# A change to a kernel

A Trainium2 kernel in raw Bass. Each change is traced through the code before it is run; then its result is given, and at the end why.

## The inputs

From the reference program:

~~~python
D_MODEL = 1024
BATCH = 1
SEQ = 512
DEPTH = 1
CTX_LEN = 256
GRID_W = 64
RET_HEADS = 8
RET_DK = 64
RET_DV = 64
QK_WIDTH = RET_HEADS * RET_DK
RET_WIDTH = RET_HEADS * RET_DV
RET_CHUNK = 128
ROPE_PAIRS_PER_AXIS = RET_DK // 4
ROPE_BASE = 10000.0
FNET_GROUPS = 4
FNET_GROUP_DIM = 128
FNET_WIDTH = FNET_GROUPS * FNET_GROUP_DIM
MIX_WIDTH = RET_WIDTH + FNET_WIDTH
Q_OFF = 0
K_OFF = Q_OFF + QK_WIDTH
V_OFF = K_OFF + QK_WIDTH
G_OFF = V_OFF + RET_WIDTH
F_OFF = G_OFF + RET_WIDTH
IN_WIDTH = F_OFF + FNET_WIDTH
PEER_HEADS = 8
PEER_D_KEY = 256
PEER_N_KEYS = 128
PEER_N_EXPERTS = PEER_N_KEYS * PEER_N_KEYS
PEER_TOPK = 16
PEER_BLOCK = 128
N_MOD = 6
EPS = 1e-6
kernel_name = 'hybrid_retention_fnet_peer_dit_layer'
_drawn_inputs = setup_inputs
def setup_inputs(seed: int = 0) -> dict:
    key = jax.random.key(seed)
    ks = jax.random.split(key, 24)
    f32 = jnp.float32
    def nrm(k, shape, scale):
        return jax.random.normal(k, shape, f32) * scale
    def gain(k, shape):
        return 1.0 + 0.05 * jax.random.normal(k, shape, f32)
    base_decay = -(5.0 + jnp.arange(RET_HEADS, dtype=f32)) * np.float32(np.log(2.0))
    return {
        'x': nrm(ks[0], (BATCH, SEQ, D_MODEL), 1.0),
        'c': nrm(ks[1], (BATCH, D_MODEL), 1.0),
        'ctx': nrm(ks[2], (BATCH, CTX_LEN, D_MODEL), 1.0),
        'c_ctx': nrm(ks[3], (D_MODEL,), 1.0),
        'w_ada': nrm(ks[4], (DEPTH, D_MODEL, N_MOD * D_MODEL), 0.5 * D_MODEL ** -0.5),
        'b_ada': nrm(ks[5], (DEPTH, N_MOD * D_MODEL), 0.01),
        'norm_pre_mix': gain(ks[6], (DEPTH, D_MODEL)),
        'norm_post_mix': gain(ks[7], (DEPTH, D_MODEL)),
        'w_in': nrm(ks[8], (DEPTH, D_MODEL, IN_WIDTH), D_MODEL ** -0.5),
        'ret_decay_fwd': base_decay[None, :] + nrm(ks[9], (DEPTH, RET_HEADS), 0.05),
        'ret_decay_bwd': base_decay[None, :] + nrm(ks[10], (DEPTH, RET_HEADS), 0.05),
        'ret_norm_gain': gain(ks[11], (DEPTH, RET_WIDTH)),
        'w_out': nrm(ks[12], (DEPTH, MIX_WIDTH, D_MODEL), MIX_WIDTH ** -0.5),
        'norm_pre_ffn': gain(ks[13], (DEPTH, D_MODEL)),
        'norm_post_ffn': gain(ks[14], (DEPTH, D_MODEL)),
        'peer_w_query': nrm(ks[15], (DEPTH, D_MODEL, PEER_HEADS * PEER_D_KEY), D_MODEL ** -0.5),
        'peer_sub_keys_1': nrm(ks[16], (DEPTH, PEER_N_KEYS, PEER_D_KEY // 2), (PEER_D_KEY // 2) ** -0.5),
        'peer_sub_keys_2': nrm(ks[17], (DEPTH, PEER_N_KEYS, PEER_D_KEY // 2), (PEER_D_KEY // 2) ** -0.5),
        'peer_u': nrm(ks[18], (DEPTH, PEER_N_EXPERTS, D_MODEL), D_MODEL ** -0.5),
        'peer_v': nrm(ks[19], (DEPTH, PEER_N_EXPERTS, D_MODEL), D_MODEL ** -0.5),
    }
def setup_inputs(seed=0):
    import zlib
    import numpy as np
    out = dict(_drawn_inputs(seed))
    spreads = {}
    factors = {'norm_post_ffn': 3.984}
    for name, (base, spread) in spreads.items():
        noise = np.random.default_rng([zlib.crc32(name.encode()), seed]).standard_normal(out[name].shape)
        drawn = base * np.exp(spread * noise) if base else spread * noise
        out[name] = jnp.asarray(drawn.astype(out[name].dtype))
    for name, factor in factors.items():
        out[name] = (out[name] * factor).astype(out[name].dtype)
    return out
~~~

## The kernel

This version passes the check below. Parts that the changes do not touch are left out, as marked.

~~~python
from contextlib import ExitStack
import math
import numpy as np
import concourse.bass as bass
from concourse import mybir
F32 = mybir.dt.float32
F32R = mybir.dt.float32r
U32 = mybir.dt.uint32
F16 = mybir.dt.float16
ALU = mybir.AluOpType
ACT = mybir.ActivationFunctionType
AX = mybir.AxisListType.X
P = 128
D = 1024
KC = D // P
N = 512
TB = N // P
NCTX = 256
CB = NCTX // P
GRID_W = 64
HEADS = 8
# ... lines 22 to 29 left out
PICKS = PH * TOPK
KEYS = 128
EB = 128
# ... lines 33 to 42 stand in the diff
X_BANKS = (2, 3, 4, 5, 6, 7, 2, 3)
X_EARLY = 6
ACT_COLUMNS = (2, 4, 6)
# ... lines 46 to 67 left out
G_EARLY = 9
# ... lines 69 to 99 left out
def gathers_at():
# ... lines 101 to 103 left out
    first = []
# ... lines 105 to 109 left out
C_C, C_BADA, C_NPM, C_NPF, C_POST, C_RET, C_DECP, C_DECH, C_END = 0, 16, 64, 72, 80, 96, 100, 108, 124
ROPE_KINDS = 6
# ... lines 112 to 117 left out
def plan_units():
    units = []
    for piece in (1, 2, 4, 0, 3):
        units += [("in", piece * W512, j) for j in range(4)]
# ... lines 122 to 128 stand in the diff
    es = ExitStack()
    with es:
        def sem(name):
            return es.enter_context(nc.semaphore(name))
        base = 16896
        K = 1024
        rA = base
        rC = rA + 32 * K
        rH = rC + 16 * K
        rD = rH + 8 * K
        rE = rD + 16 * K
        rJ = rE + 32 * K
        rF = rJ + 16 * K
        rG = rF + 16 * K
        rB = rG + 16 * K
        rI = rB + 16 * K
        rS = rI + 16 * K
        small_at = [rS]
        def at(name, offset, shape, dt=F32):
            return nc.alloc_sbuf_tensor_at(name, [P] + shape, dt, offset=offset)
        def small(name, shape, dt=F32):
            size = 4 * int(np.prod(shape))
            t = at(name, small_at[0], shape, dt)
            small_at[0] += -(-size // 64) * 64
            assert small_at[0] <= 229344
            return t
        hT_hi = at("hT_hi", rA, [KC, N], F32R)
        hT_lo = at("hT_lo", rA + 16 * K, [KC, N], F32R)
        q_dec = at("q_dec", rF, [2, 2, N])
        dec_rows = at("dec_rows", rJ + 12 * K, [PAIRS, 2, P])
        ck_w = [at("ck_w_fwd", rB + 12 * K, [CB, W512]), at("ck_w_bwd", rJ + 8 * K, [CB, W512])]
        k_w = [at("k_w_fwd", rB, [TB - 1, W512]), at("k_w_bwd", rB + 6 * K, [TB - 1, W512])]
        state = [at("state_fwd", rE + 16 * K, [TB, PAIRS, P]), at("state_bwd", rE + 24 * K, [TB, PAIRS, P])]
        xs = at("xs", rC, [TB, D])
        tab_raw = at("tab_raw", rC, [T_END])
# ... lines 164 to 177 stand in the diff
        cxT = at("cxT", rB + 8 * K, [KC, NCTX])
        gate = at("gate", rH, [TB, W512])
        gg_mix = at("gg_mix", rA + 24 * K, [D])
        gg_last = at("gg_last", rH + 4 * K, [D])
        raw = at("raw", rD, [RAW, D])
# ... lines 183 to 185 left out
        rows = [at(f"rows{i}", row_at[i], [D]) for i in range(G_EARLY)]
# ... lines 187 to 195 left out
        cx = at("cx", rJ + 8 * K, [CB, D])
# ... lines 197 to 211 left out
        cT_hi = at("cT_hi", rB, [KC, NCTX], F32R)
        cT_lo = at("cT_lo", rB + 8 * K, [KC, NCTX], F32R)
# ... lines 214 to 237 left out
        grp_w = at("grp_w", rF + 24 * K, [BUFS, CHUNKS, GRP, CHUNK])
        x2_back = at("x2_back", rI, [TB, D])
        fin = at("fin", rA, [TB, D])
        fin_sq = at("fin_sq", rD, [D])
        colp = small("colp", [C_END])
# ... lines 243 to 256 stand in the diff
        lg = small("lg", [24])
        lgt = small("lgt", [6, 24])
        ck_pos = small("ck_pos", [2, CB])
        ck_dec = small("ck_dec", [2, CB, HEADS])
        delta = small("delta", [P])
# ... lines 262 to 269 left out
        low_bits = small("low_bits", [1], U32)
        cp = small("cp", [PICKS], U32)
        sm = small("sm", [TB * PH])
        ids = small("ids", [PICKS], U32)
        sp_w = small("sp_w", [PICKS])
# ... lines 275 to 299 stand in the diff
        xn_done = sem("xn_done")
        tr_done, full_done, full_hi, full_lo = sem("tr_done"), sem("full_done"), sem("full_hi"), sem("full_lo")
        proj_taken, f_rest, rope_step = sem("proj_taken"), sem("f_rest"), sem("rope_step")
        turned = sem("turned")
        dft_r, dft_l = sem("dft_r"), sem("dft_l")
        qk_tr, qk_taken = sem("qk_tr"), sem("qk_taken")
        dft1_done, y_r, y_l, dft2_done, four_r, four_l = (
            sem("dft1_done"), sem("y_r"), sem("y_l"), sem("dft2_done"), sem("four_r"), sem("four_l"))
# ... lines 308 to 341 left out
        def unit_src(n):
            kind, c0, j = units[n]
            src = dram_k[kind].rearrange("(c p) n -> p c n", p=P)
# ... lines 345 to 371 left out
        def _(sp):
            def load_unit(n):
# ... lines 374 to 384 stand in the diff
                    sp.wait_ge(dft2_done, GROUPS)
                    sp.dma_start(x2[:], x.rearrange("(b p) d -> p b d", p=P)).then_inc(x_again, 16)
                if n == RAW:
                    sp.dma_start(rope_sb[:], rope).then_inc(tail_in, 16)
                    sp.dma_start(keys_sb[:], keys).then_inc(tail_in, 16)
                load_unit(n)
            sp.wait_ge(xn_done, 10)
            sp.dma_start(x2_dram.rearrange("(b p) d -> p b d", p=P), x2[:]).then_inc(x2_out, 16)
            def load_u(b):
                if b >= U_RING:
                    sp.wait_ge(u_lo, b - U_RING + 1)
# ... lines 396 to 443 left out
        def _(pool):
# ... lines 445 to 465 left out
            pool.memset(row_start[:, 0:1], 0.0).then_inc(iotas, 1)
            for i0, i1, at0, width in ((1, 4, 16, 8), (4, 8, 40, 4), (8, 16, 56, 1)):
# ... lines 468 to 475 stand in the diff
                pool.dma_start(part_w[u % PART_RING][:], w_ada[kc * P:(kc + 1) * P, (2 + g) * D:(3 + g) * D],
                               ).then_inc(part_in[u % PART_RING], 16)
# ... lines 478 to 480 left out
            def rest(b):
                pool.wait_ge(u_hi, b + 1)
                pool.tensor_tensor(ws_lo[b % 2][:], blk_raw[b % U_RING][:], ws_hi[b % 2][:].bitcast(F32),
                                   ALU.subtract).then_inc(u_lo, 1)
# ... lines 485 to 503 left out
        def _(act):
            act.dma_start(colp[:], cols).then_inc(cols_in, 16)
            act.dma_start(ident[:], ident_in).then_inc(ident_ld, 16)
            act.wait_ge(cols_in, 16)
# ... lines 508 to 560 stand in the diff
                    act.wait_ge(*unit_used(s - 2))
                elif s >= SPLIT:
                    act.wait_ge(*unit_used(s - SPLIT))
                act.activation(ws_hi[slot(s)][:], raw[:, n % RAW, :], ACT.Copy).then_inc(split_hi, 1)
            def take_piece(p):
# ... lines 566 to 568 left out
                for tb in (2, 3, 0, 1) if p == 2 else range(TB):
                    src = ps[:, x_banks[p][tb], :]
                    dst = [k_sb[:, tb, :], v_sb[:, tb, :], (low if tb < 2 else up_hi)[:, tb % 2, :], q_sb[:, tb, :]][p]
                    act.activation(dst, src, ACT.Copy).then_inc(proj_taken, 1)
                for cb in range(CB if p < 2 else 0):
# ... lines 574 to 597 stand in the diff
                    act.activation(lgt[:, 0, :], colp[:, C_DECP:C_END], ACT.Exp).then_inc(lg_act, 1)
                if p == 1:
# ... lines 600 to 602 left out
                    act.activation(tab_hi[:], tab_raw[:], ACT.Copy).then_inc(dft_r, 1)
                if p == 3:
# ... lines 605 to 609 left out
                    act.wait_ge(part_done, parts)
# ... lines 611 to 625 left out
            def round_y(g):
                for t in range(2):
# ... lines 628 to 630 left out
                    act.activation(y_hi[:, g % 2, t, 0:FT], ps[:, 2 * g + t, 0:FT], ACT.Copy).then_inc(y_r, 1)
            def round_four(g):
                act.wait_ge(dft2_done, g + 1)
                act.activation(four_hi[:, g, 0:HALF], ps[:, 2 * g, 0:HALF], ACT.Copy)
                act.activation(four_hi[:, g, HALF:N], ps[:, 2 * g, N - 1:HALF - 1:-1], ACT.Copy).then_inc(four_r, 1)
# ... lines 636 to 638 left out
            round_y(2)
            round_four(1)
# ... lines 641 to 647 stand in the diff
                act.activation(ret_sq[:, c2 % 2, :], ps[:, 2 * c2 + 1, :], ACT.Square).then_inc(rsq_done, 1)
            def root_ret(c2):
                act.wait_ge(rms_done, c2 + 1)
                act.activation(ret_rs[:, c2, :], ret_rs[:, c2, :], ACT.Sqrt).then_inc(rrt_done, 1)
            def round_ret(c2):
                act.wait_ge(mixr_done, c2 + 1)
                act.activation(ret_hi[:, c2, :], mix_r[:, c2, :], ACT.Copy).then_inc(ret_r, 1)
            def take_gain(i):
                act.wait_ge(gg_sum, i + 1)
                act.activation((gg_last if i // 2 else gg_mix)[:, i % 2 * 512:i % 2 * 512 + 512], ps[:, GAIN_BANKS[i], :],
# ... lines 658 to 672 stand in the diff
            round_ret(0)
            round_ret(1)
            round_unit(23)
# ... lines 676 to 680 left out
            def square_y(tb, h):
# ... lines 682 to 684 left out
                act.activation(junk2[:, 0, 0:512], ps[:, 2 * tb + h, :], ACT.Square,
                               accum_out=ss[:, 2 * tb + h:2 * tb + h + 1]).then_inc(ysq_done, 1)
# ... lines 687 to 689 left out
            def square_x(tb):
                for h in range(2):
# ... lines 692 to 694 left out
                    act.activation(junk2[:, 1, 0:512], x2[:, tb, h * 512:h * 512 + 512], ACT.Square,
                                   accum_out=ss[:, 8 + 2 * tb + h:9 + 2 * tb + h]).then_inc(xsq_done, 1)
            def root_x(tb):
                act.wait_ge(xms_done, tb + 1)
                act.activation(rs[:, 4 + tb:5 + tb], rs[:, 4 + tb:5 + tb], ACT.Sqrt, scale=1.0 / D).then_inc(xrt_done, 1)
            for tb in range(TB):
# ... lines 701 to 703 left out
                if tb >= 2:
                    round_unit(26 + tb)
                square_x(tb)
                root_x(tb)
            take_gain(2)
            take_gain(3)
            round_unit(30)
            for m in range(KC):
                if m in ACT_COLUMNS:
                    act.wait_ge(tr_done, 2 * KC + m + 1)
                    for dst in (full2[:, m, :], hT_hi[:, m, :]):
                        last = act.activation(dst, ps[:, X_BANKS[m], :], ACT.Identity, bias=mod2[:, 1, m:m + 1],
                                              scale=mod2_a[:, m:m + 1])
                    last.then_inc(full_hi, 1)
                else:
                    act.wait_ge(full_done, full_count(m))
                    act.activation(hT_hi[:, m, :], full2[:, m, :], ACT.Copy).then_inc(full_hi, 1)
            def take_q(m):
# ... lines 722 to 724 left out
                act.activation(q_t[:, m % 2, :], ps[:, Q_BANKS[m % 2], :], ACT.Copy).then_inc(q_taken, 1)
# ... lines 726 to 756 left out
            def take_w(q):
# ... lines 758 to 761 left out
                for r in range(2):
                    t0 = TOK_STEP * k + 4 * r
                    src = ps[:, 2 + r, :].rearrange("p (t b) -> p b t", t=4)
# ... lines 765 to 800 left out
            for b in range(EB):
# ... lines 802 to 806 left out
                if b % GRP == 0 and b // GRP + BUFS - 1 < GROUPS_V:
                    if b // GRP + BUFS - 1 == GROUPS_V - 1:
                        for half in range(2):
                            act.wait_ge(g_out[half], 16 * (EB // 2))
                    load_group(b // GRP + BUFS - 1)
            act.wait_ge(v_lo, EB)
            for i, tb in enumerate(FIN_ORDER):
                for h in range(2):
# ... lines 815 to 819 left out
                    act.activation(fin_sq[:, 0:512], ps[:, 2 * tb + h, :], ACT.Square,
                                   accum_out=ss[:, 2 * tb + h:2 * tb + h + 1]).then_inc(ysq_done, 1)
                act.wait_ge(yms_done, TB + i + 1)
# ... lines 823 to 840 stand in the diff
                dve.reciprocal(rs[:, first:first + count], rs[:, first:first + count]).then_inc(rs_done, 1)
                dve.wait_ge(rs_done, i + 1)
# ... lines 843 to 908 stand in the diff
                    dve.wait_ge(part_in[u % PART_RING], 16 * (u // PART_RING + 1))
                    if kc == 0:
                        dve.tensor_scalar(part_acc[g][:], part_w[u % PART_RING][:], csil[:, kc, 0:1], None,
                                          ALU.mult).then_inc(part_done, 1)
                    else:
# ... lines 914 to 926 stand in the diff
                    s = tb % 2
                    src = t[:, tb, :].rearrange("p (h a r) -> p h a r", h=HEADS, a=2)
# ... lines 929 to 936 left out
                    for a in range(2):
                        dve.tensor_tensor(one[:, :, a, :], src[:, :, a, :], table(0), ALU.mult).then_inc(rope_step, 1)
# ... lines 939 to 1169 left out
            for tb in range(TB):
# ... lines 1171 to 1176 left out
                dve.reciprocal(rs[:, tb:tb + 1], rs[:, tb:tb + 1]).then_inc(yrs_done, 1)
                dve.wait_ge(yrs_done, tb + 1)
                dve.wait_ge(y_scaled, 2 * tb + 2)
                for h in range(2):
                    part = slice(h * 512, h * 512 + 512)
                    dve.scalar_tensor_tensor(x2[:, tb, part], out_tmp[:, tb, part], rs[:, tb:tb + 1], x2[:, tb, part],
                                             ALU.mult, ALU.add).then_inc(x2_done, 1)
                if tb >= 2:
                    rest_unit(26 + tb)
                sum_x(tb)
            scaled_x(TB - 1)
            for m in range(KC + 1):
                if m < KC and m not in ACT_COLUMNS:
                    dve.wait_ge(tr_done, 2 * KC + m + 1)
                    dve.tensor_scalar(full2[:, m, :], ps[:, X_BANKS[m], :], mod2_a[:, m:m + 1], mod2[:, 1, m:m + 1],
                                      ALU.mult, ALU.add).then_inc(full_done, 1)
                if m == 3:
                    rest_unit(30)
                if m:
                    rest_of(hT_lo[:, m - 1, :], full2[:, m - 1, :], hT_hi[:, m - 1, :], 2 * KC + m - 1)
# ... lines 1197 to 1239 left out
            def search(tb, k, between):
                if tb not in TOP_ORDER[0:2]:
                    best_keys((tb,), (k,), [(h, a) for h in range(PH) for a in range(2)], between)
                first, second = tv[k][:, 0, :, :], tv[k][:, 1, :, :]
# ... lines 1244 to 1385 left out
            for i, tb in enumerate(FIN_ORDER):
# ... lines 1387 to 1400 left out
                for h in range(2):
                    part = slice(h * 512, h * 512 + 512)
                    dve.scalar_tensor_tensor(fin[:, tb, part], fin[:, tb, part], rs[:, tb:tb + 1], x2_back[:, tb, part],
                                             ALU.mult, ALU.add).then_inc(fin_done, 1)
        @block.tensor
        def _(pe):
            def split_mm(o, lh, ll, rh, rl, start, stop):
                pe.matmul(o, lh, rh, start=start, stop=False, skip_group_check=True)
                pe.matmul(o, lh, rl, start=False, stop=False, skip_group_check=True)
                return pe.matmul(o, ll, rh, start=False, stop=stop, skip_group_check=True)
# ... lines 1411 to 1472 stand in the diff
                return hi, lo
            def transpose_pair(m):
                if m >= 4:
                    pe.wait_ge(qk_taken, m - 3)
                for tb in range(TB):
                    src = (k_sb if m < 4 else q_sb)[:, tb, (m % 4) * P:(m % 4 + 1) * P]
                    last = pe.transpose(ps[:, m % 4, tb * P:(tb + 1) * P], src, ident[:])
                last.then_inc(qk_tr, 1)
            def sum_parts(first, last):
                if first == 0:
                    pe.wait_ge(part_done, parts)
# ... lines 1484 to 1518 left out
            for p in range(n_proj):
                for j in range(4):
                    s = 4 * p + j
                    pe.wait_ge(split_lo, s + 1)
                    if p == 4 and j in (1, 2):
                        states(j - 1)
# ... lines 1525 to 1538 stand in the diff
                        if p == 4 and j == 0 and r == 0:
                            pe.wait_ge(mod2_step, 1)
# ... lines 1541 to 1564 left out
            def dft1(g):
                col = slice(g * P, (g + 1) * P)
                for t in range(2):
                    bank = 2 * g + t
# ... lines 1569 to 1614 left out
            def outputs(c2):
                bank = ps[:, 2 * c2 + 1, :]
                pe.wait_ge(qd_done, 2 * c2 + 2)
                pe.wait_ge(st_taken, 4 * TB)
                for d in range(2):
                    for c in range(TB):
                        tok = slice(c * P, (c + 1) * P)
                        pe.matmul(bank[:, tok], state[d][:, c if d == 0 else TB - 1 - c, c2, :],
                                  q_dec[:, c2 % 2, d, tok], start=d == 0 and c == 0, stop=False,
                                  skip_group_check=True)
# ... lines 1625 to 1663 left out
            def out_part(s, tb, start, stop):
                half, j = OUT_UNITS[s - 20]
                hi, lo = unit_k(s)
# ... lines 1667 to 1719 left out
            def query_part(m, kc):
                s = 28 + m
                hi = ws_hi[slot(s)][:].rearrange("p (c n) -> p c n", c=KC)
                lo = ws_lo[slot(s)][:].rearrange("p (c n) -> p c n", c=KC)
# ... lines 1724 to 1752 left out
            def products(b, p, free):
# ... lines 1754 to 1756 left out
                hi = ws_hi[p][:].rearrange("p (c n) -> p c n", c=KC)
                lo = ws_lo[p][:].rearrange("p (c n) -> p c n", c=KC)
# ... lines 1759 to 1828 left out
def tables():
    rows = N // GRID_W
# ... lines 1831 to 1838 left out
    rope = np.ascontiguousarray(kinds.reshape(TB, P, ROPE_KINDS, 32).transpose(1, 0, 2, 3))
# ... lines 1840 to 1846 left out
    small = np.concatenate([np.cos(a), -np.sin(a), np.sin(a)], axis=1) / 256.0
# ... lines 1848 to 1853 left out
    fourier = np.concatenate([big, small, perm[0], perm[1], odd], axis=1)
    return rope, np.ascontiguousarray(fourier.astype(f)), np.eye(P, dtype=f)
def layout(x, c, ctx, c_ctx, w_ada, b_ada, norm_pre_mix, norm_post_mix, w_in, ret_decay_fwd, ret_decay_bwd,
# ... lines 1857 to 1861 left out
    dec = np.stack([np.asarray(ret_decay_fwd)[0], np.asarray(ret_decay_bwd)[0]])
    dec_pairs = np.repeat(dec.reshape(2, PAIRS, 2).transpose(2, 0, 1).reshape(2, 2 * PAIRS), DH, axis=0)
    dec_heads = np.broadcast_to(dec.reshape(1, 2 * HEADS), (P, 2 * HEADS))
    cols = np.concatenate([cc, col(b_ada[0], 6 * KC), col(norm_pre_mix[0], KC), col(norm_pre_ffn[0], KC),
                           col(norm_post_mix[0], KC), col(norm_post_ffn[0], KC), col(ret_norm_gain[0], PAIRS), dec_pairs,
# ... lines 1867 to 1874 stand in the diff
def kernel(**inputs):
    import concourse.bacc as bacc
    from concourse.bass_utils import run_bass_kernel_spmd
    nc = bacc.Bacc("TRN2", target_bir_lowering=False, num_devices=1)
    arrays = {n: np.ascontiguousarray(a) for n, a in layout(**inputs).items()}
# ... lines 1880 to 1887 left out
~~~

## The check

Each version is built for the chip and then run in the instruction-level simulator with its race detector on. The run must end, and the outputs must be finite and agree with the reference within bounds. A version can fail by a data race, a semaphore race, a deadlock, NaN or inf, wrong values, a read of memory that it has not written, or a refusal by the build. The simulator fills memory that was never written with NaN and refuses most reads of bytes that still belong to an earlier tile. The race detector takes semaphore waits and drains, with what follows from them, as order. Queue order serves between TensorE's matmuls and transposes, except in the row-tile case below; on another engine it does not order a compute instruction's write after an earlier compute instruction's read, whatever the distance. It also counts as data races, when nothing orders them, two engines on one PSUM bank and 32-partition quadrant, reads included; two matmuls from different row tiles of one tiling mode into one bank and quadrant; and two Pool instructions in which different Q7 cores both read or both write the same 16 partitions, the cores being counted from each operand's start partition. A wait on an engine's compute instruction covers its earlier compute instructions. Most reads of SBUF or PSUM bytes last written under another tensor's name are refused, padding included.

## Change 1, to the kernel above

~~~diff
--- before.py
+++ after.py
@@ -33,10 +33,7 @@
 NEG = -3.0e38
 RAW = 4
 SPLIT = 4
-ADA_WHOLE = 2
-ADA_HALVES = 2
-WARM = 12
-KEEP = 2
+WARM = 9
 PART_RING = 4
 OUT_UNITS = ((0, 2), (0, 3), (1, 2), (1, 3), (0, 0), (0, 1), (1, 0), (1, 1))
 Q_BANKS = (0, 1)
@@ -122,7 +119,7 @@
     units += [("out", half * W512, j) for half, j in OUT_UNITS]
     units += [("q", c * P, 0) for c in range(2 * PH)]
     return units
-def build(nc, x, ctxt, cols, w_ada, w_in, w_out, w_q, keys, u_t, u_nat, v_nat, rope, fourier, ident_in,
+def build(nc, x, ctxt, cols, ada_mix, w_ada, w_in, w_out, w_q, keys, u_t, u_nat, v_nat, rope, fourier, ident_in,
           out, g_dram, w_dram, x2_dram):
     units = plan_units()
     n_units = len(units)
@@ -164,14 +161,10 @@
         tab_lo = at("tab_lo", rC, [T_END], F32R)
         tab_hi = at("tab_hi", rC + 8 * K, [T_END], F32R)
         x2 = at("x2", rC, [TB, D])
-        ada_w = [at(f"ada_w{k}", rE + 8 * K * k if k < 4 else rF + 8 * K * (k - 4), [2 * D]) for k in range(KC)]
-        ada_hi = [None] * ADA_WHOLE + [at(f"ada_hi{i + ADA_WHOLE}", (rA, rA + 8 * K, rB, rH, rJ, rA)[i], [2 * D], F32R)
-                                       for i in range(KC - ADA_WHOLE)]
-        ada_lo = [None] * ADA_WHOLE + [at(f"ada_lo{k}", rE + 8 * K * k if k < 4 else rF + 8 * K * (k - 4), [2 * D], F32R)
-                                       for k in range(ADA_WHOLE, KC)]
-        mod_rows = at("mod_rows", rI, [2 * D])
-        junk_x = at("junk_x", rA + 16 * K, [D])
-        part_w = [at(f"part_w{i}", (rJ + 8 * K, rJ + 12 * K, rI + 8 * K, rI + 12 * K)[i], [D]) for i in range(PART_RING)]
+        ada_at = (rF, rF + 8 * K, rG, rG + 8 * K, rJ, rI + 8 * K, rI, rH)
+        ada_w = [at(f"ada_w{kc}", ada_at[kc], [KC, 2, P]) for kc in range(KC)]
+        junk_x = at("junk_x", rA + 12 * K, [D])
+        part_w = [at(f"part_w{i}", (rI + 8 * K, rI + 12 * K, rJ + 8 * K, rJ + 12 * K)[i], [D]) for i in range(PART_RING)]
         part_acc = [at(f"part_acc{g}", (rH if g < 2 else rF) + 4 * K * (g % 2), [D]) for g in range(4)]
         diag = [at("diag0", rG + 8 * K, [D]), at("diag1", rB + 8 * K, [D])]
         xT = at("xT", rA + 16 * K, [KC, N])
@@ -243,14 +236,12 @@
         ident = small("ident", [P])
         rope_sb = small("rope_sb", [TB, ROPE_KINDS, 32])
         csil = small("csil", [KC, 4])
-        csil_r = small("csil_r", [KC, 4], F32R)
         ones = small("ones", [P])
         mod2 = small("mod2", [4, KC])
         mod2_a = small("mod2_a", [KC])
         keys_sb = small("keys_sb", [2, KEYS])
         mod_a = small("mod_a", [KC, 2])
         mod_b = small("mod_b", [2 * KC, 2])
-        mod_t = small("mod_t", [2 * KC, 2])
         ss = small("ss", [16])
         rs = small("rs", [8])
         blocks = small("blocks", [P])
@@ -275,25 +266,25 @@
         sp_act = small("sp_act", [PICKS])
         sp_coef = small("sp_coef", [PICKS])
         guard = small("guard", [1])
-        junk = at("junk", rJ + 4 * K, [D])
+        junk = at("junk", rA + 8 * K, [D])
         full2 = at("full2", rI, [KC, N])
         junk2 = at("junk2", rB, [2, D])
         ps = es.enter_context(nc.psum_tensor("ps", [P, 8, 512], F32))
         y_banks = ps[:].rearrange("p (t h) n -> p t (h n)", h=2)
         wide = y_banks[:, TB - 1, :]
+        ada_sums = [ps[:, 5 if kc == 1 else 7, NCTX:NCTX + 4].rearrange("p (s t) -> p s t", s=2) for kc in range(KC)]
         eq = ps[:, 2:6, :].rearrange("p b n -> p (b n)").rearrange("p (h k a) -> p h k a", h=PH, k=TOPK)
-        cols_in, ident_ld, x_in, cx_in = sem("cols_in"), sem("ident_ld"), sem("x_in"), sem("cx_in")
+        cols_in, ident_ld, cx_in = sem("cols_in"), sem("ident_ld"), sem("cx_in")
+        x_in = [sem(f"x_in{tb}") for tb in range(TB)]
         tail_in, dft_in, x_again = sem("tail_in"), sem("dft_in"), sem("x_again")
         ada_in = [sem(f"ada_in{k}") for k in range(KC)]
         part_in = [sem(f"part_in{i}") for i in range(PART_RING)]
         raw_in = [sem(f"raw_in{i}") for i in range(RAW)]
-        ada_r, ada_l = sem("ada_r"), sem("ada_l")
         ada_used, split_hi, split_lo, split_used = (
             sem("ada_used"), sem("split_hi"), sem("split_lo"), sem("split_used"))
         iotas, silu_done, lg_step = sem("iotas"), sem("silu_done"), sem("lg_step")
-        ada_done, rows_out, modc_done, part_done = sem("ada_done"), sem("rows_out"), sem("modc_done"), sem("part_done")
+        part_done = sem("part_done")
         mod2_sum, mod2_step, diag_done, gg_sum = sem("mod2_sum"), sem("mod2_step"), sem("diag_done"), sem("gg_sum")
-        xt_taken, ct_taken = sem("xt_taken"), sem("ct_taken")
         lg_act = sem("lg_act")
         mod_step = sem("mod_step")
         sq_done, ms_done, rt_done, rs_done = sem("sq_done"), sem("ms_done"), sem("rt_done"), sem("rs_done")
@@ -374,11 +365,19 @@
                 if n >= RAW:
                     sp.wait_ge(split_lo, n - RAW + 1)
                 sp.dma_start(unit_dst(n), unit_src(n)).then_inc(raw_in[n % RAW], 16)
-            sp.dma_start(xs[:], x.rearrange("(b p) d -> p b d", p=P)).then_inc(x_in, 16)
+            def load_ada(kc):
+                sp.dma_start(ada_w[kc][:], ada_mix[kc:kc + 1, :, :].rearrange("a p n -> p (a n)")).then_inc(ada_in[kc], 16)
+            for tb in range(TB):
+                sp.dma_start(xs[:, tb, :], x[tb * P:(tb + 1) * P, :]).then_inc(x_in[tb], 16)
+            load_ada(0)
+            load_unit(0)
             sp.dma_start(cx[:], ctxt.rearrange("(b p) d -> p b d", p=P)).then_inc(cx_in, 16)
-            for kc in range(KC):
-                sp.dma_start(ada_w[kc][:], w_ada[kc * P:(kc + 1) * P, 0:2 * D]).then_inc(ada_in[kc], 16)
-            for n in range(n_units):
+            for j in range(1, RAW):
+                load_ada(2 * j - 1)
+                load_ada(2 * j)
+                load_unit(j)
+            load_ada(KC - 1)
+            for n in range(RAW, n_units):
                 if n == 8:
                     sp.dma_start(tab_raw[:], fourier).then_inc(dft_in, 16)
                 if n == 20 + RAW:
@@ -468,8 +467,10 @@
                 pool.iota(row_start[:, i0:i1], [[width, i1 - i0]], base=at0, channel_multiplier=0,
                           allow_small_or_imprecise_dtypes=True).then_inc(iotas, 1)
             pool.iota(low_bits[:], [[0, 1]], base=15, channel_multiplier=0).then_inc(iotas, 1)
-            pool.wait_ge(tr_done, 2 * KC)
+            pool.wait_ge(ada_used, 6)
             for u in range(parts):
+                if u == 2:
+                    pool.wait_ge(tr_done, 2 * KC)
                 if u >= PART_RING:
                     pool.wait_ge(part_done, u - PART_RING + 1)
                 g, kc = divmod(u, KC)
@@ -508,53 +509,23 @@
             act.wait_ge(iotas, 1)
             act.activation(csil[:, :, 0:2], colp[:, C_C:C_BADA].rearrange("p (c t) -> p c t", t=2),
                            ACT.Silu).then_inc(silu_done, 1)
-            act.wait_ge(silu_done, 1)
-            act.activation(csil_r[:, :, 0:2], csil[:, :, 0:2], ACT.Copy).then_inc(silu_done, 1)
-            def squares(srcs, first):
-                for m, (src, bank) in enumerate(srcs):
-                    if first + m:
-                        act.wait_ge(sq_done, first + m)
-                    act.activation(junk[:], src, ACT.Square, accum_out=ss[:, bank:bank + 1]).then_inc(sq_done, 1)
             act.activation(guard[:], csil[:, 0, 2:3], ACT.Sqrt)
-            act.wait_ge(x_in, 16)
-            squares([(xs[:, tb, :], tb) for tb in range(2)], 0)
+            def square(src, bank, done):
+                if done:
+                    act.wait_ge(sq_done, done)
+                act.activation(junk[:], src, ACT.Square, accum_out=ss[:, bank:bank + 1]).then_inc(sq_done, 1)
+            act.wait_ge(x_in[0], 16)
+            square(xs[:, 0, :], 0, 0)
+            act.wait_ge(x_in[2], 16)
+            square(xs[:, 2, :], 2, 1)
             act.wait_ge(ms_done, 3)
             act.activation(rs[:, 0:TB], ss[:, 0:TB], ACT.Sqrt).then_inc(rt_done, 1)
-            act.wait_ge(cx_in, 16)
-            squares([(cx[:, tb, :], TB + tb) for tb in range(CB)], 2)
-            act.wait_ge(ms_done, 4)
-            act.activation(rs[:, TB:TB + CB], ss[:, TB:TB + CB], ACT.Sqrt).then_inc(rt_done, 1)
             def round_full(src, dst, m):
                 act.wait_ge(full_done, m + 1)
                 act.activation(dst, src, ACT.Copy).then_inc(full_hi, 1)
-            def take_x(kc):
-                act.wait_ge(tr_done, 2 * kc + 1)
-                act.activation(xT[:, kc, :], ps[:, 4 + 2 * kc % 4, :], ACT.Copy).then_inc(xt_taken, 1)
-            def round_ada(kc, cols=slice(0, 2 * D)):
-                act.wait_ge(ada_in[kc], 16)
-                if kc == KC - 1:
-                    act.wait_ge(ada_used, ADA_WHOLE + 1)
-                act.activation(ada_hi[kc][:, cols], ada_w[kc][:, cols], ACT.Copy).then_inc(ada_r, 1)
-            take_x(0)
-            take_x(1)
-            round_ada(2)
-            take_x(2)
-            take_x(3)
-            round_ada(3)
-            round_ada(4)
-            take_x(4)
-            take_x(5)
-            round_ada(5)
-            round_ada(6)
-            take_x(6)
-            take_x(7)
-            for half in range(ADA_HALVES):
-                round_ada(KC - 1, slice(half * D, half * D + D))
             def round_unit(n):
                 s = n
                 raw_ready(act, n)
-                if s < SPLIT:
-                    act.wait_ge(ada_used, s + 1)
                 if 20 <= s < 20 + SPLIT:
                     act.wait_ge(ret_done, 2 if s == 20 else PAIRS)
                 elif s in (18, 19):
@@ -574,24 +545,31 @@
                     src = ps[:, c_banks[p][cb], :]
                     act.activation([ck_sb, cv_sb][p][:, cb, :], src, ACT.Copy,
                                    scale=[DH ** -0.5, 1.0][p]).then_inc(proj_taken, 1)
+            def round_column(kc, context):
+                if context:
+                    round_full(cxT[:, kc, :], cT_hi[:, kc, :], 2 * kc + 1)
+                else:
+                    round_full(xT[:, kc, :], hT_hi[:, kc, :], 2 * kc)
             round_unit(0)
-            act.wait_ge(ada_used, KC)
-            act.activation(mod_rows[0:4, 0:D], ps[0:4, 0:2, :].rearrange("p a n -> p (a n)"),
-                           ACT.Copy).then_inc(rows_out, 1)
-            act.wait_ge(ada_done, 1)
-            act.activation(mod_rows[0:4, D:3 * 512], ps[0:4, 2, :], ACT.Copy).then_inc(rows_out, 1)
+            round_column(0, False)
+            act.wait_ge(cx_in, 16)
+            square(cx[:, 0, :], TB, 2)
+            act.wait_ge(ms_done, 5)
+            act.activation(rs[:, TB:TB + CB], ss[:, TB:TB + CB], ACT.Sqrt).then_inc(rt_done, 1)
+            for kc in range(KC):
+                round_column(kc, True)
+                if kc + 1 < KC:
+                    round_column(kc + 1, False)
+                if kc % 2 == 0 and kc < KC - 2:
+                    round_unit(kc // 2 + 1)
             for p in range(n_proj):
                 for j in range(4):
                     if p == n_proj - 1 and j == 2:
                         act.wait_ge(expo_done, HEADS)
                         act.activation(mask[:], mask[:], ACT.Exp).then_inc(mask_done, 1)
                         take_piece(p - 1)
-                    if p or j:
+                    if p:
                         round_unit(4 * p + j)
-                    if p == 0:
-                        for kc in range(2 * j, 2 * j + 2):
-                            round_full(xT[:, kc, :], hT_hi[:, kc, :], 2 * kc)
-                            round_full(cxT[:, kc, :], cT_hi[:, kc, :], 2 * kc + 1)
                 if 0 < p < n_proj - 1:
                     take_piece(p - 1)
                 if p == 0:
@@ -641,7 +619,7 @@
             round_y(3)
             round_four(2)
             round_four(3)
-            def square(c2):
+            def square_ret(c2):
                 act.wait_ge(ret_done, c2 + 1)
                 if c2 >= 2:
                     act.wait_ge(rsum_done, c2 - 1)
@@ -658,15 +636,15 @@
                                ACT.Copy).then_inc(gg_step, 1)
             act.wait_ge(dft1_done, 8)
             take_gain(0)
-            square(0)
+            square_ret(0)
             root_ret(0)
-            square(1)
+            square_ret(1)
             round_unit(20)
             root_ret(1)
-            square(2)
+            square_ret(2)
             take_gain(1)
             root_ret(2)
-            square(3)
+            square_ret(3)
             round_unit(21)
             round_unit(22)
             root_ret(3)
@@ -823,18 +801,15 @@
                 act.activation(rs[:, tb:tb + 1], rs[:, tb:tb + 1], ACT.Sqrt, scale=1.0 / D).then_inc(yrt_done, 1)
         @block.vector
         def _(dve):
-            dve.wait_ge(silu_done, 2)
-            dve.tensor_tensor(csil_r[:, :, 2:4], csil[:, :, 0:2], csil_r[:, :, 0:2].bitcast(F32),
-                              ALU.subtract).then_inc(silu_done, 1)
-            dve.wait_ge(x_in, 16)
-            for tb in (2, 3):
-                if tb == 3:
-                    dve.wait_ge(ms_done, 1)
-                dve.tensor_tensor_reduce(junk_x[:], xs[:, tb, :], xs[:, tb, :], 1.0, 0.0, ALU.mult, ALU.add,
-                                         ss[:, tb:tb + 1]).then_inc(ms_done, 1)
-            def scaled(i, t, first, count):
-                dve.wait_ge(sq_done, 2 * i + 2)
-                dve.wait_ge(ms_done, 2 + i)
+            dve.wait_ge(silu_done, 1)
+            def square(src, bank, done):
+                if done:
+                    dve.wait_ge(ms_done, done)
+                dve.tensor_tensor_reduce(junk_x[:], src, src, 1.0, 0.0, ALU.mult, ALU.add,
+                                         ss[:, bank:bank + 1]).then_inc(ms_done, 1)
+            def scaled(i, t, first, count, by_act, by_dve):
+                dve.wait_ge(sq_done, by_act)
+                dve.wait_ge(ms_done, by_dve)
                 dve.tensor_scalar(ss[:, first:first + count], ss[:, first:first + count], 1.0 / D, EPS, ALU.mult,
                                   ALU.add).then_inc(ms_done, 1)
                 dve.wait_ge(rt_done, i + 1)
@@ -843,66 +818,40 @@
                 for tb in range(count):
                     dve.tensor_scalar(t[:, tb, :], t[:, tb, :], rs[:, first + tb:first + tb + 1], None,
                                       ALU.mult).then_inc(xn_done, 1)
-            scaled(0, xs, 0, TB)
-            scaled(1, cx, TB, CB)
+            dve.wait_ge(x_in[1], 16)
+            square(xs[:, 1, :], 1, 0)
+            dve.wait_ge(x_in[3], 16)
+            square(xs[:, 3, :], 3, 1)
+            scaled(0, xs, 0, TB, 2, 2)
             steps = [0]
             def lgs(ins):
                 steps[0] += 1
                 ins.then_inc(lg_step, 1)
                 dve.wait_ge(lg_step, steps[0])
-            def modulation(bank, bada, gain):
-                rows = ps[:, bank, 0:8 * KC].rearrange("p (c t) -> p c t", t=4)
-                bias = colp[:, bada:bada + 2 * KC].unsqueeze(2).broadcast_to([P, 2 * KC, 2])
-                dve.tensor_tensor(mod_t[:], rows[:, :, 0:2], bias, ALU.add).then_inc(mod_step, 1)
-                dve.wait_ge(mod_step, 1)
-                dve.tensor_tensor(mod_b[:], rows[:, :, 2:4], mod_t[:], ALU.add).then_inc(mod_step, 1)
-                dve.wait_ge(mod_step, 2)
-                dve.scalar_tensor_tensor(mod_a[:], mod_b[:, KC:2 * KC, :], 1.0,
-                                         colp[:, gain:gain + KC].unsqueeze(2).broadcast_to([P, KC, 2]),
-                                         ALU.add, ALU.mult).then_inc(mod_step, 1)
-                dve.wait_ge(mod_step, 3)
-            def take_context(kc):
-                dve.wait_ge(tr_done, 2 * kc + 2)
-                dve.tensor_copy(cxT[:, kc, :], ps[:, 4 + (2 * kc + 1) % 4, 0:NCTX]).then_inc(ct_taken, 1)
-            def rest_ada(kc, half=0, cols=slice(0, 2 * D)):
-                dve.wait_ge(ada_r, kc - ADA_WHOLE + 1 + half)
-                dve.tensor_tensor(ada_lo[kc][:, cols], ada_w[kc][:, cols], ada_hi[kc][:, cols].bitcast(F32),
-                                  ALU.subtract).then_inc(ada_l, 1)
-            for kc in range(4):
-                take_context(kc)
-            rest_ada(2)
-            rest_ada(3)
-            take_context(4)
-            take_context(5)
-            for kc in range(4, KC - 1):
-                rest_ada(kc)
-            for half in range(ADA_HALVES):
-                rest_ada(KC - 1, half, slice(half * D, half * D + D))
-            take_context(6)
-            take_context(7)
-            dve.wait_ge(ada_done, 1)
-            dve.wait_ge(rows_out, 1)
-            dve.tensor_copy(mod_rows[0:4, 3 * 512:2 * D], ps[0:4, 3, :]).then_inc(rows_out, 1)
             def rest_unit(n):
                 dve.wait_ge(split_hi, n + 1)
                 dve.tensor_tensor(ws_lo[slot(n)][:], raw[:, n % RAW, :], ws_hi[slot(n)][:].bitcast(F32),
                                   ALU.subtract).then_inc(split_lo, 1)
-            rest_unit(0)
-            dve.wait_ge(modc_done, 1)
-            modulation(4, C_BADA, C_NPM)
+            def modulation(kc):
+                dve.wait_ge(ada_used, kc + 1)
+                dve.tensor_tensor(mod_b[:, kc::KC, :], ada_sums[kc],
+                                  colp[:, C_BADA + kc:C_BADA + 2 * KC:KC].unsqueeze(2).broadcast_to([P, 2, 2]),
+                                  ALU.add).then_inc(mod_step, 1)
+                dve.wait_ge(mod_step, 2 * kc + 1)
+                dve.tensor_scalar(mod_a[:, kc, :], mod_b[:, KC + kc, :], 1.0, colp[:, C_NPM + kc:C_NPM + kc + 1], ALU.add,
+                                  ALU.mult).then_inc(mod_step, 1)
+                dve.wait_ge(mod_step, 2 * kc + 2)
+            def modulated(kc, context):
+                t, src = ((xT, ps[:, 6, :]), (cxT, ps[:, 7, 0:NCTX]))[context]
+                dve.wait_ge(tr_done, 2 * kc + context + 1)
+                dve.tensor_scalar(t[:, kc, :], src, mod_a[:, kc, context:context + 1], mod_b[:, kc, context:context + 1],
+                                  ALU.mult, ALU.add).then_inc(full_done, 1)
             def rest_of(dst, src, hi, m):
                 dve.wait_ge(full_hi, m + 1)
                 dve.tensor_tensor(dst, src, hi.bitcast(F32), ALU.subtract).then_inc(full_lo, 1)
-            def modulated(kc):
-                for m, t in ((2 * kc, xT), (2 * kc + 1, cxT)):
-                    if kc == 0:
-                        dve.wait_ge(xt_taken, KC)
-                        dve.wait_ge(ct_taken, KC)
-                    dve.tensor_scalar(t[:, kc, :], t[:, kc, :], mod_a[:, kc, m % 2:m % 2 + 1],
-                                      mod_b[:, kc, m % 2:m % 2 + 1], ALU.mult, ALU.add).then_inc(full_done, 1)
-            def modulated_rest(kc):
-                for m, t, hi, lo in ((2 * kc, xT, hT_hi, hT_lo), (2 * kc + 1, cxT, cT_hi, cT_lo)):
-                    rest_of(lo[:, kc, :], t[:, kc, :], hi[:, kc, :], m)
+            def modulated_rest(kc, context):
+                t, hi, lo = ((xT, hT_hi, hT_lo), (cxT, cT_hi, cT_lo))[context]
+                rest_of(lo[:, kc, :], t[:, kc, :], hi[:, kc, :], 2 * kc + context)
             def add_parts(i):
                 for u in part_group(i):
                     g, kc = divmod(u, KC)
@@ -914,13 +863,22 @@
                         dve.wait_ge(part_done, u)
                         dve.scalar_tensor_tensor(part_acc[g][:], part_w[u % PART_RING][:], csil[:, kc, 0:1],
                                                  part_acc[g][:], ALU.mult, ALU.add).then_inc(part_done, 1)
-            for j in range(4):
-                modulated(2 * j)
-                modulated_rest(2 * j)
-                modulated(2 * j + 1)
-                modulated_rest(2 * j + 1)
-                if j < 3:
-                    rest_unit(j + 1)
+            modulation(0)
+            modulated(0, 0)
+            rest_unit(0)
+            modulated_rest(0, 0)
+            dve.wait_ge(cx_in, 16)
+            square(cx[:, 1, :], TB + 1, 3)
+            scaled(1, cx, TB, CB, 3, 4)
+            for kc in range(KC):
+                modulated(kc, 1)
+                modulated_rest(kc, 1)
+                if kc + 1 < KC:
+                    modulation(kc + 1)
+                    modulated(kc + 1, 0)
+                    modulated_rest(kc + 1, 0)
+                if kc % 2 == 0 and kc < KC - 2:
+                    rest_unit(kc // 2 + 1)
             rsteps = [0]
             def rope(t, kind, tbs):
                 for tb in tbs:
@@ -1411,62 +1369,30 @@
             def keep_busy(count):
                 for _ in range(count):
                     pe.matmul(ps[:, 7, :], ones[:], ones[:, 0:1].broadcast_to([P, 512]), start=True, stop=True)
-            def ada_chunk(kc):
+            def ada_products(kc):
                 pe.wait_ge(ada_in[kc], 16)
-                for n in range(4):
-                    last = pe.matmul(ps[0:4, n, :], csil[:, kc, :], ada_w[kc][:, n * 512:(n + 1) * 512],
-                                     start=kc == 0, stop=False, skip_group_check=True)
+                if kc >= 2:
+                    pe.wait_ge(full_done, 2 * kc)
+                for s in range(2):
+                    for k in range(KC):
+                        last = pe.matmul(ada_sums[kc][:, s, :], ada_w[kc][:, k, s, :], csil[:, k, 0:2], start=k == 0,
+                                         stop=k == KC - 1, skip_group_check=True)
                 last.then_inc(ada_used, 1)
-            def ada_split(kc):
-                halves = ADA_HALVES if kc == KC - 1 else 1
-                for half in range(halves):
-                    cols = range(half * 4 // halves, (half + 1) * 4 // halves)
-                    pe.wait_ge(ada_r, kc - ADA_WHOLE + 1 + half)
-                    for n in cols:
-                        pe.matmul(ps[0:4, n, :], csil_r[:, kc, :], ada_hi[kc][:, n * 512:(n + 1) * 512], start=False,
-                                  stop=False, skip_group_check=True)
-                    pe.wait_ge(ada_l, kc - ADA_WHOLE + 1 + half)
-                    for n in cols:
-                        last = pe.matmul(ps[0:4, n, :], csil_r[:, kc, :], ada_lo[kc][:, n * 512:(n + 1) * 512],
-                                         start=False, stop=kc == KC - 1, skip_group_check=True)
-                    if half < halves - 1:
-                        last.then_inc(ada_used, 1)
-                last.then_inc(ada_used if kc < KC - 1 else ada_done, 1)
-            def transposed(kc):
-                for m in (2 * kc, 2 * kc + 1):
-                    if m < 2:
-                        pe.wait_ge(xn_done, (TB, TB + CB)[m])
-                    if m >= 4:
-                        pe.wait_ge(ct_taken if m % 2 else xt_taken, kc - 1)
-                    for tb in range(CB if m % 2 else TB):
-                        src = (cx if m % 2 else xs)[:, tb, kc * P:(kc + 1) * P]
-                        last = pe.transpose(ps[:, 4 + m % 4, tb * P:(tb + 1) * P], src, ident[:])
-                    last.then_inc(tr_done, 1)
+            def transposed(kc, context):
+                if kc:
+                    pe.wait_ge(full_done, 2 * kc - 1 + 2 * context)
+                else:
+                    pe.wait_ge(xn_done, (TB, TB + CB)[context])
+                for tb in range(CB if context else TB):
+                    src = (cx if context else xs)[:, tb, kc * P:(kc + 1) * P]
+                    last = pe.transpose(ps[:, 6 + context, tb * P:(tb + 1) * P], src, ident[:])
+                last.then_inc(tr_done, 1)
             pe.wait_ge(iotas, 2)
             keep_busy(WARM)
             pe.wait_ge(silu_done, 1)
-            ada_chunk(0)
+            ada_products(0)
             pe.wait_ge(ident_ld, 16)
-            for kc in range(4):
-                transposed(kc)
-            ada_chunk(1)
-            transposed(4)
-            transposed(5)
-            pe.wait_ge(silu_done, 3)
-            ada_split(2)
-            ada_split(3)
-            transposed(6)
-            transposed(7)
-            for kc in range(4, KC):
-                ada_split(kc)
-            pe.wait_ge(xt_taken, KC - 1)
-            for ch in range(2 * KC):
-                if ch % KC == 0:
-                    pe.wait_ge(rows_out, 1 if ch == 0 else 3)
-                last = pe.transpose(ps[:, 4, 4 * ch:4 * ch + 4], mod_rows[0:4, ch * P:(ch + 1) * P], ident[0:4, 0:4])
-            last.then_inc(modc_done, 1)
-            pe.wait_ge(ct_taken, KC)
-            keep_busy(KEEP)
+            transposed(0, 0)
             def unit_k(s):
                 hi = ws_hi[slot(s)][:].rearrange("p (c n) -> p c n", c=2)
                 lo = ws_lo[slot(s)][:].rearrange("p (c n) -> p c n", c=2)
@@ -1525,14 +1451,29 @@
                     hi, lo = unit_k(s)
                     rows_of = [(hT_hi, hT_lo, tb, x_banks[p][tb]) for tb in range(TB)]
                     rows_of += [(cT_hi, cT_lo, cb, c_banks[p][cb]) for cb in range(len(c_banks[p]))]
-                    for kk in range(2 if p == 0 else 0):
-                        kc = 2 * j + kk
-                        for r, (th, tl, tb, bank) in enumerate(rows_of):
-                            if r in (0, TB):
-                                pe.wait_ge(full_lo, 2 * kc + 1 + r // TB)
-                            last = split_mm(ps[:, bank, :], th[:, kc, tb * P:(tb + 1) * P],
-                                            tl[:, kc, tb * P:(tb + 1) * P], hi[:, kk, :], lo[:, kk, :], kc == 0,
-                                            kc == KC - 1)
+                    def row_product(kc, r):
+                        th, tl, tb, bank = rows_of[r]
+                        return split_mm(ps[:, bank, :], th[:, kc, tb * P:(tb + 1) * P], tl[:, kc, tb * P:(tb + 1) * P],
+                                        hi[:, kc % 2, :], lo[:, kc % 2, :], kc == 0, kc == KC - 1)
+                    for kc in range(2 * j, 2 * j + 2) if p == 0 else ():
+                        if kc:
+                            transposed(kc, 1)
+                            if kc + 1 < KC:
+                                transposed(kc + 1, 0)
+                        pe.wait_ge(full_lo, 2 * kc + 1)
+                        for r in range(TB):
+                            if kc and r == 2 and kc + 1 < KC:
+                                ada_products(kc + 1)
+                            row_product(kc, r)
+                        if kc == 0:
+                            transposed(1, 0)
+                            ada_products(1)
+                            transposed(0, 1)
+                        pe.wait_ge(full_lo, 2 * kc + 2)
+                        for r in range(TB, TB + CB):
+                            if kc == 0 and r == TB + 1:
+                                pe.wait_ge(mod_step, 3)
+                            last = row_product(kc, r)
                     for r, (th, tl, tb, bank) in enumerate(rows_of if p else ()):
                         if j == 0 and bank_free[p][r]:
                             pe.wait_ge(proj_taken, bank_free[p][r])
@@ -1867,8 +1808,10 @@
                            dec_heads], axis=1)
     keys = np.stack([np.asarray(peer_sub_keys_1)[0].T, np.asarray(peer_sub_keys_2)[0].T], axis=1)
     u_t = np.asarray(peer_u)[0].reshape(EB, P, KC, P).transpose(0, 3, 2, 1).reshape(EB, P, D)
+    ada = np.asarray(w_ada)[0]
+    ada_mix = ada[:, 0:2 * D].reshape(KC, P, 2, KC, P).transpose(3, 1, 0, 2, 4).reshape(KC, P, 2 * D)
     rope, fourier, ident = tables()
-    return {"x": np.asarray(x)[0], "ctxt": np.asarray(ctx)[0], "cols": cols, "w_ada": np.asarray(w_ada)[0],
+    return {"x": np.asarray(x)[0], "ctxt": np.asarray(ctx)[0], "cols": cols, "ada_mix": ada_mix, "w_ada": ada,
             "w_in": np.asarray(w_in)[0], "w_out": np.asarray(w_out)[0],
             "w_q": np.asarray(peer_w_query)[0], "keys": keys, "u_t": u_t, "u_nat": np.asarray(peer_u)[0], "v_nat": np.asarray(peer_v)[0],
             "rope": rope, "fourier": fourier, "ident_in": ident}
~~~

### Trace

1. The hunks, in order.
- Constants: `WARM` 12 to 9; `ADA_WHOLE`, `ADA_HALVES`, `KEEP` go.
- `build` takes `ada_mix`.
- SBUF: `ada_w` becomes eight 8 KiB `[KC, 2, P]` tiles at rF, rF+8K, rG, rG+8K, rJ, rI+8K, rI, rH. `ada_hi`, `ada_lo`, `mod_rows` go, and `junk_x` and `part_w` move.
- Small tiles: `csil_r` and `mod_t` go.
- `junk` moves to rA+8K. `ada_sums` sits in bank 7 (bank 5 for kc 1), columns 256:260. `x_in` is split in four; several semaphores go.
- SP: loads interleaved.
- Pool: part loads wait on `ada_used` 6, and from u = 2 on `tr_done` 16.
- ACT: squares of blocks 0 and 2 and of context 0, `round_column`, a rename to `square_ret`.
- DVE: squares, `scaled` with explicit counts, `modulation` per kc, `modulated` straight from banks 6 and 7.
- PE: `ada_products`, `transposed(kc, context)`, and a new order inside p = 0.
- Host: `ada_mix` layout.

2. Is the host layout right? `reshape(KC, P, 2, KC, P)` gives (k, p, s, kc, n), and `transpose(3, 1, 0, 2, 4)` gives (kc, p, k, s, n). The tile is read as `ada_w[kc][:, k, s, :]` against `csil[:, k, 0:2]`, contracting over p and k. Output partition n is column s*1024 + kc*128 + n. The bias slice for kc = 7 takes columns 23 and 31 of `colp`, the shift and scale entries. The values agree. Argument order and dictionary order both place `ada_mix` after `cols`.

3. Is the load legal? The destination `ada_w[kc][:]` is [128, 8, 2, 128] and the source `ada_mix[kc:kc+1, :, :].rearrange("a p n -> p (a n)")` is [128, 2048]. Element counts and contiguity match, but the ranks differ. The Trainium skill does not say whether the builder compares shapes. This remains a modest risk of refusal.

4. Do moved SBUF tiles collide? `part_w` 0 and 1 cover `ada_w[5]`, and `pool.wait_ge(ada_used, 6)` follows products 0 to 5. `part_w` 2 and 3 cover `cx`, closed by `tr_done` 16. `part_acc` 0 and 1 cover `ada_w[7]`; DVE has passed `ada_used` 8 in `modulation(7)` by then. `junk` covers `hT_hi` columns 4 and 5. Its last write is `sq_done` 3, which DVE awaits in `scaled(1, ...)` before any `full_done` of 9, the count awaited by the write of `hT_hi[:, 4, :]`. `junk_x` covers columns 6 and 7 and is written by DVE before those `full_done` counts. No collision appears.

5. Statistics counts. ACT gives `sq_done` 1 and 2 for blocks 0 and 2; DVE gives `ms_done` 1 and 2 for blocks 1 and 3. `scaled(0, xs, 0, TB, 2, 2)` makes `ms_done` 3, which ACT awaits before its root. Then context 1 makes 4, `scaled(1, ..., 3, 4)` makes 5, and ACT awaits 5. `xn_done` reaches 4, then 6. These hold.

6. The two start flags in `ada_products`: for s = 1, k = 0 the start clears bits over bank 7 in all four quadrants, but the PSUM page says only bits clear, not data. The s = 0 group is finished, so its two columns survive. For kc = 1 the sums are in bank 5, read at `mod_step` 3, and PE waits `mod_step` 3 before row TB+1. `c_banks[0]` is left out, though the wait fits bank 5 being that row's bank.

7. Next, `tr_done`. PE raises it once per `transposed` call, so its counts follow PE's program order:
- before the projections, `transposed(0, 0)`: 1
- j = 0, kc = 0, after four rows, `transposed(1, 0)`: 2
- then `ada_products(1)`, then `transposed(0, 1)`: 3
- kc = 1: `transposed(1, 1)`: 4, `transposed(2, 0)`: 5
- kc = 2: `transposed(2, 1)`: 6, `transposed(3, 0)`: 7
- kc = 7: `transposed(7, 1)`: 16.

DVE waits `dve.wait_ge(tr_done, 2 * kc + context + 1)`: (0,0) 1, (0,1) 2, (1,0) 3, (1,1) 4, (2,0) 5, (2,1) 6.

From (1,1) on the numbers match. (1,0) asks for 3 and its transpose was 2, so it waits longer than needed. (0,1) asks for 2, but its transpose is the third.

8. Could anything else order `modulated(0, 1)` behind `transposed(0, 1)`? DVE runs `modulation(0)`, `modulated(0, 0)`, `rest_unit(0)`, `modulated_rest(0, 0)`, the context square, `scaled(1, ...)`, then `modulated(0, 1)`. The waits in that run are on `cx_in`, `ms_done`, `sq_done`, `rt_done`, `rs_done` and `tr_done` 2. ACT's part in them follows `full_done` 1 and `ms_done` 5, nothing of PE's later work. PE's `transposed(0, 1)` itself waits `xn_done` 6, raised by the DVE instruction just before the read. After `xn_done` 6, DVE may start reading `ps[:, 7, 0:NCTX]` as soon as `transposed(1, 0)` has finished, while PE is only beginning to write that range. `ada_used` 2 is awaited in `modulation(1)`, after the read, and would not cover the later transpose anyway.

So a PE write and a DVE read of bank 7, same bytes and all quadrants, have no order. The PSUM page lists exactly this pair as a collision. The values read would be leftovers of `keep_busy` (written under `ps`, hence neither NaN nor unwritten), so a read-of-unwritten refusal is not the first symptom.

9. Do the remaining waits deadlock before that? `transposed(1, 0)` needs `full_done` 1, present. `transposed(1, 1)` needs 3, from `modulated(1, 0)`, which needs `ada_used` 2 and `tr_done` 3, both earlier on PE. `ada_products(2)` needs `full_done` 4, whose transpose came before it. `ada_products(3)` needs 6, from `modulated(2, 1)`, again transposed earlier. No cycle shows in the printed lines.

10. Weighing: the layout, counts and SBUF overlays close. The wait for the first context column is met by the second token column's transpose, and this holds on every schedule because no edge exists at all. Wrong values would follow, yet the race detector should speak first. Refusal over the differing DMA ranks is the lesser alternative. The forecast is a data race on bank 7.

Verdict before the run: it fails with a data race (chance of passing: 4 in 100).

### Result

The version failed with a data race.

~~~text
PsumBankConflict: PSUM bank conflict (core 0): PE WRITE(ps) and the earlier DVE READ(ps) both use PSUM bank 7, partitions 0-31, and nothing orders them: the earlier instruction is DVE instruction #22 and engine PE is only synchronized with DVE instructions through #21.
Prior Instruction I-4488 : DVE TensorScalarPtr wait:S[tr_done]>=2 out=[dt.float32@cxT_84_set:[[2048, 128], [1, 256]]] in=[dt.float32@ps_set+3584:[[4096, 128], [1, 256]], dt.float32@mod_a_180_set+1:[[16, 128], [1, 1]], dt.float32@mod_b_181_set+1:[[32, 128], [1, 1]]] op0=AluOpType.mult reverse0=False op1=AluOpType.add reverse1=False apply_transpose=False is_tensor_scalar_addr=False is_scalar_tensor_tensor=False is_tensor_tensor_scan=False negate_second_output=False  update:S[full_done]++1
Current Instruction I-8026 :  PE Matmult wait:S[xn_done]>=6 out=[dt.float32@ps_set+3584:[[4096, 128], [1, 128]]] in=[dt.float32@ident_173_set:[[128, 128], [1, 128]], dt.float32@cx_118_set:[[2048, 128], [1, 128]]] start_tensor_calc=True stop_tensor_calc=True is_transpose=True tile_size=(128, 128) tile_position=(0, 0) 
~~~

## Trying a fix

Steps 7 and 8 found it: DVE #22, the `tr_done` >= 2 read of bank 7 into `cxT`, is `modulated(0, 1)`; the PE write with `xn_done` >= 6 is `transposed(0, 1)`, third on `tr_done`. The read needs count 3, which keeps PE's new order.

~~~diff
--- before.py
+++ after.py
@@ -844,5 +844,5 @@
             def modulated(kc, context):
                 t, src = ((xT, ps[:, 6, :]), (cxT, ps[:, 7, 0:NCTX]))[context]
-                dve.wait_ge(tr_done, 2 * kc + context + 1)
+                dve.wait_ge(tr_done, 3 if context and kc == 0 else 2 * kc + context + 1)
                 dve.tensor_scalar(t[:, kc, :], src, mod_a[:, kc, context:context + 1], mod_b[:, kc, context:context + 1],
                                   ALU.mult, ALU.add).then_inc(full_done, 1)
~~~

Count 3 puts the read behind `transposed(0, 1)`, and that transpose waits only for `xn_done` 6, raised before the read, so no cycle forms. `modulated(1, 0)` keeps count 3, already reached and no less than its own 2. Later bank 7 writes wait for `full_done` 3, 4 and 5, past the reads. The remaining risk is a second fault in left-out bank tables, unit slots or overlays that the early stop hid; it seems the smaller part. Chance of passing: 82 in 100.

The patched version failed with a data race.

~~~text
RaceCondition: Single-core race (core 0)
WRITE(tab_raw_60) without proper synchronization with prior op READ(xs_59) which is PE instruction #232, but this WRITE is only synchronized with PE instructions through #217. The current op is SDMA packets on HWDGE queue of SP (qSPDynamicHW) engines 0,1,2,3,4,5,6,7,8,9,10,11,12,13,14,15 (#23 on engine 0).
Prior Instruction I-8226 :  PE Matmult wait:S[full_done]>=11 out=[dt.float32@ps_set+3072:[[4096, 128], [1, 128]]] in=[dt.float32@ident_173_set:[[128, 128], [1, 128]], dt.float32@xs_59_set+768:[[4096, 128], [1, 128]]] start_tensor_calc=True stop_tensor_calc=True is_transpose=True tile_size=(128, 128) tile_position=(0, 0) 
[cut]
~~~

### A second try, on top of the first

The first try's bank 7 fault is gone and another that it hid now shows. The SP load of `tab_raw` overwrites `xs` at rC while PE reads it. PE #232 waits `full_done` >= 11 and reads `xs` from element 768, so it is in `transposed(6, 0)`: 2 * 6 - 1 = 11, 6 * 128 = 768. The rest of the message is cut. SP issues the load at n == 8, last held by `split_lo` 4 from `load_unit(7)`. The change moved `rest_unit(3)` behind `modulated(5, 0)`, while columns 6 and 7 are transposed later; before it, every transpose preceded the projections. The load needs the last `xs` reader, `transposed(7, 0)`, the 15th `tr_done`. Pool's loads over `cx` already wait for 16, so the missing wait belongs at this load.

~~~diff
--- before.py
+++ after.py
@@ -380,4 +380,5 @@
             for n in range(RAW, n_units):
                 if n == 8:
+                    sp.wait_ge(tr_done, 2 * KC - 1)
                     sp.dma_start(tab_raw[:], fourier).then_inc(dft_in, 16)
                 if n == 20 + RAW:
~~~

Count 15 covers every PE read of `xs`; the ACT and DVE uses already lie behind `split_lo` 4. The 16th increment follows the counted ones on PE, so it cannot race the wait. No cycle forms: units 0 to 3 and all `ada_w` loads are issued earlier, and the transposes need nothing later from SP. What remains is a further overlay that relied on the old early transposes in left-out lines, a moderate risk. Chance of passing: 80 in 100.

The patched version passed the check.

The run confirms both waits together: count 3 for the first context column and `tr_done` 15 before the `tab_raw` load; it was not run on a chip. The patch cures both faults and keeps PE's new order. The added wait also holds SP's later loads, which stand behind it in SP's queue, until `transposed(7, 0)` is done. "The change moved `rest_unit(3)` behind `modulated(5, 0)`" is false: it already stood there, and the change moved the transposes.

## Why change 1 failed

By the PSUM page, two engines on one bank and quadrant need an order. A reader's counting wait puts it behind the write only where the count reaches the reader's own producer, or something that follows it. Before the change PE transposed token and context columns in strict turn, so the counts `2 * kc + 1` in `take_x` and `2 * kc + 2` in `take_context` fitted. The change put the same counts into `modulated` but let `transposed(1, 0)` run before `transposed(0, 1)`.

The second rule: a DMA that writes over a reused buffer has to be ordered after the last read of it. Before the change `modulated(0)` waited for `xt_taken` at `KC`, taken from all eight token transposes, so every later `split_lo` implied that PE was done with `xs`. The change removed `xt_taken` and moved every transpose but the first in among the row products.

A chip would be harmed too (not run). DVE could read bank 7 before the transpose had written it, giving stale values, and an overlap raises `PSUM_COLLISION`. The table load could replace token columns that PE had yet to transpose.

The trace in hindsight. The forecast was right, and steps 7 and 8 decided it.

Step 4's "No collision appears" is false, as is step 10's claim that the SBUF overlays close. Step 4 left out `tab_raw` over `xs`, and the run of the first try reported that race.

The build accepted the load that step 3 doubted. Step 6 rests in part on the left-out `c_banks`, as it says itself. Step 8's list of waits is incomplete: that run also waits on `ada_used` 1, `mod_step`, `tr_done` 1, `split_hi` 1 and `full_hi` 1. None of them follows `transposed(0, 1)`, so its conclusion stands.

To carry over. When a change reorders producers that share one counting semaphore, list the increments in the producer's program order and match each consumer's count to its own producer. Also recheck, for each write over a reused buffer, whether a reader has moved out of what the waits before that write cover.
